# A change to a kernel

A Trainium2 kernel in Tile. Each change is traced through the code before it is run; then its result is given, and at the end why.

## The inputs

From the reference program:

~~~python
D_MODEL = 1024
BATCH = 1
SEQ = 1024
DEPTH = 2
CTX_LEN = 256
GRID_W = 64
N_MIXERS = 3
EPS = 1e-6
D_FF = 4 * D_MODEL
ATTN_HEADS = 8
ATTN_HD = D_MODEL // ATTN_HEADS // 2
ATTN_VD = 2 * ATTN_HD
QK_COLS = ATTN_HEADS * 2 * ATTN_HD
V_COLS = ATTN_HEADS * ATTN_VD
Q_BLOCK = 128
ROPE_BASE = 10000.0
S5_GROUP = 16
S5_GROUPS = D_MODEL // S5_GROUP
S5_STATE = 64
S5_CHUNK = 128
LRU_BW = 256
LRU_WIDTH = ((4 * D_MODEL // 3 + LRU_BW - 1) // LRU_BW) * LRU_BW
LRU_BLOCKS = LRU_WIDTH // LRU_BW
LRU_C = 8.0
CONV_W = 4
CONV_LEFT = 2
kernel_name = "hybrid_diffattn_s5_rglru_ctxprefix"
~~~

The reference program's inputs, by name, type and shape:

~~~text
x: float32 [1, 1024, 1024]
c: float32 [1, 1024]
ctx: float32 [1, 256, 1024]
c_ctx: float32 [1024]
ada_w: float32 [2, 1024, 6144]
ada_b: float32 [2, 6144]
norm_g: float32 [2, 4, 1024]
mlp_w1: float32 [2, 1024, 4096]
mlp_w2: float32 [2, 4096, 1024]
attn_w_qkv: float32 [1, 1024, 3072]
attn_w_o: float32 [1, 1024, 1024]
attn_lambda: float32 [1, 4, 64]
attn_subln: float32 [1, 128]
s5_a_re: float32 [1, 2, 64, 64]
s5_a_im: float32 [1, 2, 64, 64]
s5_b_re: float32 [1, 2, 64, 64, 16]
s5_b_im: float32 [1, 2, 64, 64, 16]
s5_c_re: float32 [1, 2, 64, 16, 64]
s5_c_im: float32 [1, 2, 64, 16, 64]
s5_log_dt: float32 [1, 2, 64]
s5_d: float32 [1, 1024]
s5_w_glu: float32 [1, 1024, 2048]
lru_w_in: float32 [0, 1024, 3072]
lru_conv_w: float32 [0, 4, 1536]
lru_conv_b: float32 [0, 1536]
lru_w_gate: float32 [0, 2, 2, 6, 256, 256]
lru_b_gate: float32 [0, 2, 2, 1536]
lru_a_param: float32 [0, 2, 1536]
lru_w_out: float32 [0, 1536, 1024]
~~~

## The kernel

This version passes the check below. Parts that the changes do not touch are left out, as marked.

~~~python
import numpy as np
import concourse.bass as bass
import concourse.tile as tile
from concourse import mybir
F32 = mybir.dt.float32
F32R = mybir.dt.float32r
I32 = mybir.dt.int32
AF = mybir.ActivationFunctionType
ALU = mybir.AluOpType
AX = mybir.AxisListType
KB = 256
EPS = 1e-6
# ... lines 13 to 52 left out
class Prog:
    def __init__(self, tc, I, out, dbg=None, stop=None):
        self.tc, self.nc, self.I, self.out = tc, tc.nc, I, out
# ... lines 56 to 72 left out
    def bank(self, i, n=512):
        return self.PS[:, i * 512 : i * 512 + n]
# ... lines 75 to 81 left out
    def drain(self):
        while self.bg:
            self.step()
    def stages(self, fns, gap=None):
        at = max([self.epi_at] + [at + len(f) for at, f in self.epi]) if gap is None else self.epi_at
# ... lines 87 to 97 left out
    def mm3(self, out, ah, al, bh, bl, first, last, **kw):
        mm = self.nc.tensor.matmul
        mm(out, ah, bh, start=first, stop=False, **kw)
        mm(out, ah, bl, start=False, stop=False, **kw)
        mm(out, al, bh, start=False, stop=last, **kw)
    def split(self, hi, lo, src, lo_eng=None):
        self.nc.scalar.activation(hi, src, AF.Copy)
# ... lines 105 to 109 left out
    def rms(self, src, junk):
        st = self.stat.next()
        self.nc.scalar.activation(junk, src, AF.Square, scale=1.0 / 32, accum_out=st[:, 0:1])
        self.nc.gpsimd.tensor_scalar(st[:, 1:2], st[:, 0:1], EPS, 1.0, ALU.add, ALU.mult)
        self.rsqrt(st[:, 2:3], st[:, 1:2])
        return st[:, 2:3]
    def setup(self):
        nc, I = self.nc, self.I
# ... lines 118 to 124 left out
        rows, rows2, rows3 = self.fv(0, 128), self.fv(0.5, 128)[0:96], self.fv(1, 128)[0:64]
# ... lines 126 to 134 left out
        self.dma(rows[0:8, :], I["c"].rearrange("o (k p) -> (o k) p", p=128))
        self.dma(rows[8:16, :], I["c_ctx"].rearrange("(k p) -> k p", p=128))
        b = self.misc.next()
        nc.tensor.transpose(b[:, 0:16], rows[0:16, :], self.ident[0:16, 0:16])
# ... lines 139 to 192 left out
    def ada_half_products(self, ws, l, seg, half, acc, t=None):
# ... lines 194 to 198 left out
        if t is None:
            t = self.adat[:, 0:128]
            nc.scalar.activation(t, acc, AF.Copy)
# ... lines 202 to 243 left out
    def to_feature(self, tiles, A, B, hi, lo, banks, tmps, k, eng=None, act=False):
        nc = self.nc
        b = banks.next()
        n = 128 * len(tiles)
        for i, t in enumerate(tiles):
# ... lines 249 to 257 left out
    def v_norm(self, g):
        tiles = []
# ... lines 260 to 262 left out
        for x in xs:
            for sl in range(2):
                r = self.rms(x[:, sl], self.f0(4.5, 1024))
                self.nc.gpsimd.tensor_scalar(x[:, sl], x[:, sl], r, 1.0, ALU.mult, ALU.mult)
                tiles.append(x[:, sl])
        return tiles
    def phase_v(self):
        nc, I = self.nc, self.I
# ... lines 271 to 274 left out
        banks = [Ring([self.bank(i) for i in b]) for b in ((4, 6), (4, 6, 7), (4, 6, 7))]
        proj = Ring([self.bank(i) for i in range(4)])
# ... lines 277 to 289 left out
        def feature(g, k, eng=None):
            m = 1 if g == 2 else 0
            self.to_feature(tiles[g], A[:, m], B[:, m], self.hT[g][0], self.hT[g][1], banks[g], tmps[g], k, eng, k % 2 == 1)
# ... lines 293 to 295 left out
        def out(b, nb, g, i):
            kt = (2 + 4 * g + i) if g < 2 else i
            s = stg.next()
            nc.scalar.activation(s[:, 0], b, AF.Copy)
# ... lines 300 to 303 left out
        tiles = [self.v_norm(0)]
        acc = self.bank(5)
        for half in range(2):
            for seg in (1, 0):
                self.ada_half(0, seg, half, self.bank(5 if seg else 7))
# ... lines 309 to 318 left out
        tiles.append(self.v_norm(1))
# ... lines 320 to 324 left out
        tiles.append(self.v_norm(2))
        raws = load(Ring([self.f0(32.5, 1024), self.f0(36.5, 1024)]), 1, (3, 2))
        tok = [(g, i) for g in range(3) for i in range(len(self.G_TILES[g]))]
        for nb in range(2):
            for n, (g, i) in enumerate(tok[4 * (1 - nb) :]):
                if nb == 0 and n < 2:
                    for k in range(4 * n, 4 * n + 4):
                        feature(2, k)
                b = proj.next()
                ks = range(7, -1, -1) if (nb, n) in ((0, 5), (1, 0)) else range(8)
                for k in ks:
                    product(b, g, i, k, ks)
                if nb == 0 and n == 1:
                    raws += load(Ring([self.fv(0, 1024), self.fv(4, 1024)]), 1, (1, 0))
                elif nb == 0 and n == 5:
                    weights(raws, range(3, -1, -1), [None] * 4)
                out(b, nb, g, i)
                if nb and n == 1:
                    queries = self.b_start()
                if nb and n:
                    next(queries, None)
                self.step(6 if nb and n else 7)
        self.drain()
        for _ in queries:
            pass
    def proj_weights(self, h, T):
        wq = self.I["attn_w_qkv"][0].rearrange("(k p) n -> p k n", p=128)
        raw = shaped(self.raw.next(), (8, 128))
        self.dma(raw, wq[:, :, 1024 * T + 128 * h : 1024 * T + 128 * h + 128])
        wt = []
        def split(half):
            hi, lo = self.wr.next()
            self.split(hi, lo, raw[:, 4 * half : 4 * half + 4], self.nc.gpsimd)
            wt.extend((hi[:, j], lo[:, j]) for j in range(4))
            return wt
        return split
    def proj_group(self, h, T, g, wt):
        nc = self.nc
        n, c0 = self.G_TOK[g], (256, 768, 0)[g]
        b = self.qb.next()[:, 0:n]
        scale = 1.0 if T else -0.125
        t = slice(c0 - 256, c0 + 256)
        hT = self.hT[g]
        q, sw, qc, s = self.rq, self.rs, self.rc, self.stg[:, :, 0:n]
        def product(k):
            return lambda: self.mm3(b, wt[k][0], wt[k][1], hT[0][:, k], hT[1][:, k], k == 0, k == 7)
        def out():
            dst = self.Kd if T else self.Qd
            self.dma(dst[h % 2, :, :, c0 : c0 + n].rearrange("l p n -> p l n"), s.bitcast(F32))
        def direct():
            nc.scalar.activation(s[:, 0], b, AF.Copy, scale=scale)
            nc.vector.scalar_tensor_tensor(s[:, 1], b, scale, s[:, 0].bitcast(F32), ALU.mult, ALU.subtract)
            out()
        def evac():
            nc.scalar.activation(q, b, AF.Copy, scale=scale)
            nc.vector.scalar_tensor_tensor(qc, b, scale, self.cosT[:, t], ALU.mult, ALU.mult)
            for j in range(4):
                self.dma(sw[32 * j : 32 * j + 32], q[32 * (j ^ 1) : 32 * (j ^ 1) + 32])
        def sine():
            nc.gpsimd.tensor_tensor(sw, sw, self.sinT[:, t], ALU.mult)
        def add():
            nc.vector.tensor_tensor(qc, qc, sw, ALU.add)
        def store():
            self.split(s[:, 0], s[:, 1], qc)
            out()
        return [product(k) for k in range(8)], [direct] if g == 2 else [evac, None, sine, add, store]
    def lam_setup(self):
        nc, I = self.nc, self.I
        t, pr = self.fv(0, 256), self.fv(1, 2, 64)
        self.dma(t, I["attn_lambda"].rearrange("o a b -> o (a b)").to_broadcast((128, 256)))
        t4 = shaped(t, (2, 2, 64))
        nc.vector.tensor_tensor(pr, t4[:, :, 0], t4[:, :, 1], ALU.mult)
        st = self.lamc = self.cst.tile([128, 12], F32, name="lamc")
        nc.vector.tensor_reduce(st[:, 0:2], pr, AX.X, ALU.add)
        nc.scalar.activation(st[:, 2:4], st[:, 0:2], AF.Exp)
        nc.scalar.activation(st[:, 4:6], st[:, 2:4], AF.Ln)
        nc.vector.tensor_tensor(st[:, 4:6], st[:, 0:2], st[:, 4:6], ALU.subtract)
        nc.vector.tensor_scalar(st[:, 4:6], st[:, 4:6], 1.0, None, ALU.add)
        nc.vector.tensor_tensor(st[:, 2:4], st[:, 2:4], st[:, 4:6], ALU.mult)
        nc.vector.tensor_tensor(st[:, 6:7], st[:, 3:4], st[:, 2:3], ALU.subtract)
        nc.vector.tensor_scalar(st[:, 6:7], st[:, 6:7], -0.2, None, ALU.add)
        self.neglam = st[:, 6:7]
        self.dma(st[:, 7:8], I["attn_subln"].rearrange("o e -> e o"))
        nc.vector.tensor_scalar(st[:, 7:8], st[:, 7:8], 0.8, None, ALU.mult)
        self.sg = st[:, 7:8]
        self.ones = st[:, 8:9]
        nc.vector.memset(self.ones, 1.0)
# ... lines 412 to 432 stand in the diff
            for t in range(2):
                for c in range(2):
                    i = 512 * t + 1024 * c
                    ts(p[c][:, 256 * t : 256 * t + 256], self.PS[:, i : i + 256], 1.0, None, ALU.mult, ALU.min,
                       accum_out=sm[:, 2 * t + c : 2 * t + c + 1])
        else:
            for c in range(2):
                ts(p[c], self.PS[:, 1280 * c : 1280 * c + 1280], 1.0, None, ALU.mult, ALU.min, accum_out=sm[:, c : c + 1])
    def exps(self, u, c, p, sm, s0, sn):
        nc = self.nc
        if u == 0:
            for t in range(2):
                x = p[c][:, 256 * t : 256 * t + 256]
                nc.scalar.activation(x, x, AF.Exp, bias=sm[:, 2 * t + c : 2 * t + c + 1], scale=-1.0,
                                     accum_out=(sn if c else s0)[:, t : t + 1])
        else:
            nc.scalar.activation(p[c], p[c], AF.Exp, bias=sm[:, c : c + 1], scale=-1.0,
                                 accum_out=sn[:, 0:1] if c else s0[:, u + 1 : u + 2])
    def combine(self, u, p, s0, sn):
        v = self.nc.vector
        for t in range(2 if u == 0 else 1):
            q = t if u == 0 else u + 1
            v.reciprocal(sn[:, 2:3], sn[:, t : t + 1])
            v.scalar_tensor_tensor(sn[:, 3:4], s0[:, q : q + 1], sn[:, 2:3], self.neglam, ALU.mult, ALU.mult)
            k = slice(256 * t, 256 * t + 256) if u == 0 else slice(0, 1280)
            v.scalar_tensor_tensor(p[0][:, k], p[1][:, k], sn[:, 3:4], p[0][:, k], ALU.mult, ALU.add)
    def w_part(self, u, w, n, tb):
        if u == 0:
            for kt in range(2):
                for t in range(2):
                    self.nc.tensor.transpose(tb[:, 256 * kt + 128 * t : 256 * kt + 128 * t + 128],
                                             w[:, 256 * t + 128 * kt : 256 * t + 128 * kt + 128], self.ident)
            return shaped(tb, (2, 256)), self.wT[0][:, 0:2], self.wT[1][:, 0:2]
        k0, k1 = ((0, 4), (4, 6), (6, 10))[n]
        for kt in range(k0, k1):
            self.nc.tensor.transpose(tb[:, 128 * (kt - k0) : 128 * (kt - k0) + 128],
                                     w[:, 128 * kt : 128 * kt + 128], self.ident)
        qs = slice(128 * ((u - 1) % 2), 128 * ((u - 1) % 2) + 128)
        return shaped(tb[:, 0 : 128 * (k1 - k0)], (k1 - k0, 128)), self.wT[0][:, k0:k1, qs], self.wT[1][:, k0:k1, qs]
    def w_evac(self, tb, hi, lo, direct):
        nc = self.nc
        if direct:
            nc.scalar.activation(hi, tb, AF.Copy)
            nc.vector.tensor_tensor(lo, tb, hi.bitcast(F32), ALU.subtract)
        else:
            m, n = tb.shape[1:]
            t = shaped(self.wraw.next()[:, 0 : m * n], (m, n))
            nc.scalar.activation(t, tb, AF.Copy)
            nc.gpsimd.tensor_scalar(hi, t, 1.0, 0.0, ALU.mult, ALU.add)
            nc.gpsimd.tensor_tensor(lo, t, hi.bitcast(F32), ALU.subtract)
    def manual(self):
        nc = self.nc
        return self.tc.manual_schedule(engines={nc.tensor.engine, nc.vector.engine, nc.scalar.engine, nc.gpsimd.engine})
    AHEAD = {0: ((1, 2), (1, 0)), 2: ((1, 1),), 3: ((0, 2),), 5: ((0, 0),), 7: ((0, 1),)}
    def b_start(self):
        self.rq, self.rs, self.rc = self.fv(0, 512), self.fv(2, 512), self.fv(4, 512)
        self.cosT, self.sinT = self.wv(8, 1024), self.wv(12, 1024)
        self.raw = Ring([self.wv(0, 1024), self.wv(4, 1024)])
        self.wr = Ring([(self.rv(4 * i, 4, 128), self.rv(4 * i + 2, 4, 128)) for i in range(3)])
        self.stg = self.rv(12, 2, 512)
        self.qb = Ring([self.bank(i) for i in (4, 5)])
        splits = [self.proj_weights(0, 1), self.proj_weights(0, 0)]
        self.dma(self.cosT, self.I["cos_t"])
        self.dma(self.sinT, self.I["sin_t"])
        post = []
        for split, T in zip(splits, (1, 0)):
            split(0)
            wt = split(1)
            for g in (2, 0, 1):
                products, rest = self.proj_group(0, T, g, wt)
                for f in products:
                    f()
                for f in post:
                    f()
                rest[0]()
                post = rest[2:]
                yield
        for f in post:
            f()
    def phase_b(self):
        nc, mm = self.nc, self.nc.tensor.matmul
# ... lines 514 to 523 left out
        pb = self.bank(6)
        loaded = {}
        def load_k(h, c):
            K = loaded[h, "k", c] = self.rv(0, 1280) if (h, c) == (7, 1) else Kr.next()
            for k0, k1 in ((0, 256), (256, 1280)):
                self.dma(K[:, k0:k1].bitcast(F32), self.Kd[h % 2, c, :, k0:k1])
# ... lines 530 to 533 left out
        def load_q(h, pair):
            Q = Qr.next()
            cols = slice(256 * pair, 256 * pair + 256)
            self.dma(Q.bitcast(F32), self.Qd[h % 2, :, :, cols].rearrange("l p n -> p l n"))
            loaded[h, pair] = Q
        def values(h, pair):
            V = loaded[h, "v"]
            last = 2 if pair == 0 else 10
            for kt in range(last):
                self.mm3(pb[:, 0:256], V[0][:, kt], V[1][:, kt], self.wT[0][:, kt], self.wT[1][:, kt],
                         kt == 0, kt == last - 1)
        hst = self.fv(7, 3, 8, 10)
        def pair_out(h, pair):
            d = o7[pair % 2] if h == 7 else o
            nc.scalar.activation(d, pb[:, 0:256], AF.Copy)
# ... lines 549 to 551 left out
        def pair_sums(h, pair):
            for i in range(2):
                mm(pb[:, 256 + i : 257 + i], sq[:, 128 * i : 128 * i + 128], self.ones, start=True, stop=True)
            nc.scalar.activation(hst[:, 1, h, 2 * pair : 2 * pair + 2], pb[:, 256:258], AF.Copy)
# ... lines 556 to 563 left out
        def norm_rows(h):
            nc.tensor.transpose(pb[0:10, 384:512], hst[:, 2, h], self.ident)
            rT = nrb[0:10, 0:128]
            nc.scalar.activation(rT, pb[0:10, 384:512], AF.Copy)
# ... lines 568 to 589 left out
        diag, ones = self.fv(3, 2, 128), self.fv(0, 128)
        def norm7(pair):
# ... lines 592 to 599 left out
            def norm():
                mm(b, ones, diag.rearrange("p a b -> p (a b)"), start=True, stop=True)
# ... lines 602 to 615 left out
        def beside7(u):
            if u == 0:
                self.oT = self.hgroups()
                nc.vector.memset(ones, 1.0)
            if u < 2:
                wsplit6(u + 1)
            for g, k0, k1 in {0: ((2, 0, 6),), 1: ((0, 0, 3),), 2: ((0, 3, 6),), 3: ((1, 0, 3),), 4: ((1, 3, 6),)}.get(u, ()):
                c0 = (256, 768, 0)[g]
                for j in range(2):
                    self.dma(self.oT[g][j][:, k0:k1].bitcast(F32),
                             self.on[k0:k1, j, :, c0 : c0 + self.G_TOK[g]].rearrange("k p n -> p k n"))
        def wo_group(i):
            g = 2 if i > 7 else i // 4
            c0 = 128 * (i - self.G_TILES[g][0])
            b = self.bank(i - 6 if 6 < i < 8 else 7)
# ... lines 631 to 633 left out
            def out():
                wsum = wsums.next()
                nc.scalar.activation(wsum, b, AF.Copy)
# ... lines 637 to 639 left out
        self.qb = Ring([self.bank(7)])
# ... lines 641 to 646 left out
        prev, todo, sums, post, tail, run7 = None, [], [], [], [], []
# ... lines 648 to 658 left out
        with self.manual():
            for n in range(72 + 5):
# ... lines 661 to 665 left out
                parts = 3 if prev and prev[1] else 1 if prev else 0
# ... lines 667 to 670 left out
                if front:
                    K = loaded[h, 'k', 0], loaded[h, 'k', 1]
                    pair = (u + 1) // 2
                    Q = loaded[h, pair]
# ... lines 675 to 686 left out
                    self.scores(u, Q, K)
# ... lines 688 to 707 left out
                for part in range(3):
                    if part < parts:
                        tb = pb[:, 256:512] if part == 1 else self.bank(7 if part == 2 and not groups else 5)
                        t = self.w_part(prev[1], prev[2], part, tb)
                        ready.append((*t, part == 0))
                    if not late or part == 2:
                        evac()
                    if part == 1:
                        next_post()
                    if front and part < 2:
                        self.exps(u, part, p, sm, s0, sn)
                    if front and part == 1:
                        self.combine(u, p, s0, sn)
                    if late and part == 1:
                        evac()
                    if part == 0:
# ... lines 724 to 728 left out
                    if part == (2 if n < 73 else 0):
                        while sums and sums[0][0] <= n:
                            sums.pop(0)[1]()
                    for f in fills[part]:
# ... lines 733 to 797 left out
    def s5_prep(self):
        nc, I = self.nc, self.I
# ... lines 800 to 866 left out
        def to_cols(rows, T, c0, n):
            for i in range(0, n, 4):
                b = self.misc.next()
                m = min(4, n - i)
                for j in range(m):
                    nc.tensor.transpose(b[:, 128 * j : 128 * j + 128],
                                        rows[:, i + j].rearrange("p a b -> p (a b)"), self.ident)
                nc.scalar.activation(T[:, :, c0 + i : c0 + i + m], b[:, 0 : 128 * m].rearrange("p (c x) -> p x c", c=m),
                                     AF.Copy)
# ... lines 876 to 951 left out
    def s5_tables(self, o, w, acc, acc2):
        nc, I = self.nc, self.I
        v, tt = nc.vector, nc.vector.tensor_tensor
        ins = [(y(x, 4, 34), y(x + 0.5625, 4, 32), y(x + 1.0625, 4, 32))
# ... lines 956 to 965 left out
        def load(i):
            x0 = 4 * todo[i]
            for dst, src in zip(ins[i % 3], (self.tpd, self.tcd, self.tbd)):
                self.dma(dst, src[:, x0 : x0 + 4])
        def matrices(i):
            (tp, tc_, tb_), W, XT, q = ins[i % 3], Wr[i % 2], XTr[i % 2], todo[i]
# ... lines 972 to 981 left out
        def products(i):
            tb_, W, XT, Xs, q = ins[i % 3][2], Wr[i % 2], XTr[i % 2], Xr[i % 2], todo[i]
# ... lines 984 to 986 left out
            nc.scalar.activation(Xs.rearrange("p x n -> p (x n)"), acc, AF.Copy)
# ... lines 988 to 993 left out
            nc.scalar.activation(Ks[:, q % 2], acc2[:, 0:128], AF.Copy)
# ... lines 995 to 1027 left out
    def s5_phases(self, o):
# ... lines 1029 to 1033 left out
        def fill(T, n, first):
            nc.gpsimd.memset(T[:, :, 0], 0)
            g(T[:, :, 1], first, T[:, :, 0], ALU.add)
# ... lines 1037 to 1055 left out
    def phase_c(self):
        nc, I = self.nc, self.I
        t = [self.fv(4 * i, 1024) for i in range(10)]
        tmps = Ring([self.fv(40, 512), self.fv(42, 512)])
        G = [self.fv(44, 1024), self.fv(48, 1024)]
# ... lines 1061 to 1064 left out
        yb = Ring([self.bank(i) for i in range(4)])
        tb = Ring([self.bank(5), self.bank(6)])
        order = (2, 0, 1)
        def finish(g, i, y):
# ... lines 1069 to 1071 left out
            def s0():
                self.tile_dma(x0, i, x)
                st = self.stat.next()
                nc.scalar.activation(b, y, AF.Square, scale=1.0 / 32, accum_out=st[:, 1:2])
                nc.scalar.activation(b, a, AF.Square, scale=1.0 / 32, accum_out=st[:, 0:1])
                nc.vector.tensor_tensor(b, y, G[m][:, 512:1024], ALU.mult)
                nc.gpsimd.tensor_scalar(st[:, 0:1], st[:, 0:1], st[:, 1:2], EPS, ALU.add, ALU.add)
                self.rsqrt(st[:, 2:3], st[:, 0:1])
                nc.gpsimd.tensor_tensor(a, a, G[m][:, 0:512], ALU.mult)
                r[0] = st[:, 2:3]
# ... lines 1082 to 1086 left out
            def s3():
                nc.scalar.activation(t[i], x, AF.Copy, scale=r[1])
# ... lines 1089 to 1098 left out
        for nb in range(2):
# ... lines 1100 to 1107 left out
            for g in order:
                for i in self.G_TILES[g]:
# ... lines 1110 to 1112 left out
                    k0 = 0 if nb else 6
                    for k in range(k0, 8):
                        self.mm3(y, hh[:, k], hl[:, k], wt[k][0], wt[k][1], k == k0, k == 7)
# ... lines 1116 to 1124 left out
    PRODUCTS = (("A11", "B11", "P"), ("S1", "T1", "R"), ("S2", "T2", "P"), ("S4", "B22", "R"), ("S3", "T3", "P"),
                ("A12", "B21", "Q"), ("A22", "T4", "P"))
    def second_group(self, feature, tmps, off):
        raw = {}
        def one(k):
# ... lines 1130 to 1141 left out
        self.stages([lambda k=k, f=f: f(k) for i in range(4) for k, f in ((i, one), (i + 4, one), (i, sums))])
# ... lines 1143 to 1159 left out
    def product(self, b, a, x, first, last, **kw):
        ah, al = (shaped(a[:, j], (4, 128)) for j in range(2))
        for k in range(4):
            self.mm3(b, ah[:, k], al[:, k], x[0][:, k], x[1][:, k], first and k == 0, last and k == 3, **kw)
# ... lines 1164 to 1194 left out
    def pair_products(self, w, B, mb, tmps, emit):
# ... lines 1196 to 1198 left out
        sums = {"S4": ("S2", 0, 1), "S3": ("S1", 1, 1), "A12": ("A11", 0, 0)}
        for n, x, bank in self.PRODUCTS:
            b = banks[bank]
            self.product(b, w[n], B[x], n in ("A11", "S1", "A12"), True, skip_group_check=True)
            if n in kept:
                nc.scalar.activation(kept[n], b, AF.Copy)
# ... lines 1205 to 1217 left out
    def down(self, y, acc, hid, w, first, parts=1):
# ... lines 1219 to 1223 left out
        if first:
            nc.scalar.activation(acc, y, AF.Copy)
            return
        m = 1024 // parts
# ... lines 1228 to 1232 left out
    def mlp0_head(self):
        B = self.B = self.blocks()
        raw, ring = Ring([self.wv(8 + 2 * i, 512) for i in range(4)]), Ring([self.rv(48 + 4 * i, 2, 512) for i in range(4)])
        mb = Ring([self.bank(i) for i in (4, 7, 0, 1, 2, 3)])
# ... lines 1237 to 1250 left out
    def mlp0_up(self):
# ... lines 1252 to 1254 left out
        acc, mb = self.bank(3), Ring([self.bank(i) for i in (0, 1, 2, 4, 5, 6, 7)])
# ... lines 1256 to 1272 left out
        self.drain()
    def mlp0_start(self):
# ... lines 1275 to 1283 left out
        self.yb = Ring([self.PS[:, x : x + 1024] for x in (2048, 3072, 0)])
        self.bg = [self.s5_phases(40), self.s5_tables(40, 0, self.bank(3), self.bank(2))]
# ... lines 1286 to 1301 left out
    def mlp0_group(self, q, g, after):
        for n, i in enumerate(self.G_TILES[g]):
# ... lines 1304 to 1306 left out
            after(i)
    def mlp0_down(self):
# ... lines 1309 to 1313 left out
        self.drain()
# ... lines 1315 to 1331 left out
    def mlp0_rows(self, m):
        rd = lambda x: self.view(self.RD, x, (1024,)).bitcast(F32)
        rows = [self.wv(12, 1024), rd(24), rd(28)] if m else [self.wv(x, 1024) for x in (0, 4, 8)]
        for t, (l, seg) in zip(rows, ((0, 5), (1, 1), (1, 0))):
            self.row_bc(t, l, seg, m)
        self.m0rows = rows
# ... lines 1338 to 1357 left out
    def m0_tile(self, i):
        nc = self.nc
        v, pool = nc.vector, nc.gpsimd
        G, A, B = self.m0rows
        y, junk = self.yacc[i], self.PS[:, 1024:2048]
        x, w = self.m0_buffers(i)
        st = self.tl.next()
        ms, r = (st[:, j : j + 1] for j in range(2))
        def squares(row, eng):
            nc.scalar.activation(junk, y, AF.Square, scale=1.0 / 32, accum_out=ms)
            eng.tensor_tensor(w, y, row, ALU.mult)
        def first():
# ... lines 1370 to 1382 left out
        return [first, root, residual, second, root, modulate]
    def rms2(self, src, eps=EPS):
        nc = self.nc
        st = self.stat.next()
        for h in range(2):
            nc.scalar.activation(self.bank(3), src[:, 512 * h : 512 * h + 512], AF.Square, scale=1.0 / 32,
                                 accum_out=st[:, h : h + 1])
        nc.gpsimd.tensor_scalar(st[:, 0:1], st[:, 0:1], st[:, 1:2], eps, ALU.add, ALU.add)
        self.rsqrt(st[:, 2:3], st[:, 0:1])
        return st[:, 2:3]
    def s5(self):
        nc = self.nc
        v, act, pool, mm = nc.vector, nc.scalar, nc.gpsimd, nc.tensor.matmul
# ... lines 1396 to 1425 left out
        def trig(n, d):
# ... lines 1427 to 1430 left out
            act.activation(Pc, Pc, AF.Copy, scale=-2.0, bias=1.0)
        def xbank(n, d, j):
            b = 1024 * ((4 * n + 2 * d + j) % 3)
            return self.PS[:, b : b + 1024]
        def inputs(n, d):
            X = slots[n % 2][0] if n else shaped(x_first, (2, 4, 192))
            cols = slice(0, 160) if d == 0 else slice(32, 192)
            for j in range(2):
                b = xbank(n, d, j)
                for i in range(4):
                    o = 512 * (i // 2) + 160 * (i % 2)
                    mm(b[:, o : o + 160], X[:, d, i, 64 * j : 64 * j + 128], U[:, 4 * n + i, cols], start=True, stop=True)
# ... lines 1443 to 1450 left out
        def decay(n, d):
            x0 = 64 * d + 4 * n
            act.activation(rs[d][n % 2][:, :, 1:160], bcast(r8[:, x0 : x0 + 4], 2, 159), AF.Copy)
# ... lines 1454 to 1463 left out
        def outputs(n):
            X, W1, T, W2, _ = slots[n % 2]
            for i in range(4):
                o = self.bank(6 + n % 2)[:, 128 * i : 128 * i + 128]
                mm(o, U[:, 4 * n + i, 32:160], T[:, i], start=True, stop=False)
                for d in range(2):
                    for j, W in enumerate((W1, W2)):
                        mm(o, cs[d][n % 2][j][:, i], W[:, d, i], start=False, stop=d == 1 and j == 1)
# ... lines 1472 to 1474 left out
        def tr_out(kb, g, b):
            hi, lo = gT[g][0][:, kb], gT[g][1][:, kb]
            act.activation(hi, b, AF.Copy, scale=0.5)
# ... lines 1478 to 1484 left out
        with self.manual():
            act.activation(U[:, :, 160:192], U[:, :, 0:32], AF.Copy)
# ... lines 1487 to 1495 left out
            for n in range(19):
                run, m = n < 16, n - 2
                gelu = 0 <= m < 16
                bank, other = self.bank(6 + n % 2), self.bank(7 - n % 2)
                y = shaped(bank, (4, 8, 16))
# ... lines 1501 to 1522 left out
                if gelu:
                    act.activation(u, u, AF.Copy, bias=1.0)
# ... lines 1525 to 1546 left out
                for i, (a, b) in enumerate(mods):
                    if n == b:
                        self.ada_half_products(halves[i % 2 if i > 2 else 0], 1, 2 + i // 2, i % 2, self.PS[:, 1856:1984])
                if n + 1 < 16:
                    phase(n + 1, 1)
                if 3 <= n < 19:
                    tr((n - 3) // 2, 1 - n % 2, bank)
# ... lines 1554 to 1560 left out
            tr_out(7, 1, bank)()
    def glu(self):
        nc, I = self.nc, self.I
        wr = Ring([self.rv(4 * i, 2, 512) for i in range(14)])
        y1 = [self.fv(4 * i, 1024) for i in range(8)]
        G = self.fv(32, 1024)
        for _ in self.rows_out(1, self.bank(3)):
# ... lines 1568 to 1571 left out
        yb = Ring([self.bank(i) for i in (0, 1, 2, 4)])
# ... lines 1573 to 1575 left out
        for g in range(2):
# ... lines 1577 to 1596 left out
            if g == 0:
                self.glu_done(0, y1, G, spare, tmps, Ring([self.bank(6), self.bank(7)]))
        self.advance()
        self.glu_done(1, y1, G, [self.fv(36, 1024)] + spare[1:], tmps, Ring([self.bank(3)]))
    def glu_done(self, g, y1, G, xs, tmps, tb):
        nc = self.nc
        A, B = self.modc[:, 1, 4, 0], self.modc[:, 1, 3, 0]
        def finish(t, x):
# ... lines 1605 to 1614 left out
            def s3():
                nc.scalar.activation(y, y, AF.Copy, scale=r[1])
            self.stages((s0, s1, s2, s3), 1)
        tiles = range(4 * g, 4 * g + 4)
        for t, x in zip(tiles, xs):
            finish(t, x)
        feature = lambda k, tmps: self.to_feature([y1[t] for t in tiles], A, B, *self.hT[g], tb, tmps, k, act=k % 2 == 1)
# ... lines 1622 to 1625 left out
    RUNS = ((0, True), (1, True), (0, False), (1, False), (0, False), (1, True), (0, False))
    def mlp1_up(self):
# ... lines 1628 to 1632 left out
        mb = Ring([self.bank(i) for i in banks])
        ft, st = Ring([self.fv(2 * i, 512) for i in range(16)]), Ring([self.fv(32 + 2 * i, 512) for i in range(5)])
# ... lines 1635 to 1643 left out
        def sums(p, i):
            tt, a = nc.gpsimd.tensor_tensor, lambda j, g: kept[p, j, g]
            t = kept[p, i] = st.next()
# ... lines 1647 to 1681 left out
    def mlp1_start(self):
        free = self.banks1[:4]
        self.sets = [[self.bank(i) for i in x] for x in (free, [i for i in range(8) if i not in free])]
# ... lines 1685 to 1687 left out
        self.K = None
# ... lines 1689 to 1695 left out
    def mlp1_load(self, s):
# ... lines 1697 to 1702 left out
        elif n == 0:
            self.w2_block(self.K[0][fp], fp, 0, 0)
            if fp > 11:
                self.w2_block(self.K[0][fp - 12], fp - 12, 0, 0)
        elif n in (2, 5):
            self.w2_block(self.K[1][fp], fp, 1, 1 if n == 2 else 0)
        self.raws[s] = a, b
    def mlp1_prep(self, s):
# ... lines 1711 to 1713 left out
        if s >= 4:
            k1, k3 = (k[fp] for k in self.K)
            if n == 1:
                tt(k1, b, k1, ALU.subtract)
            elif n in (2, 6):
                tt(k1, k3, k1, ALU.subtract)
            elif n == 4:
                tt(k3, k3, b, ALU.subtract)
            b = k3 if n in (3, 4, 5) else k1
        self.ops[s] = self.halves(a, self.slots.next()), self.halves(b, self.slots.next())
    def mlp1_down(self):
        nc = self.nc
        v, act = nc.vector, nc.scalar
        self.K = [[self.view(k, 2 * j, (512,)) for j in range(16)] for k in (self.K1, self.K3)]
# ... lines 1728 to 1732 left out
        def products(s, t):
            n, fp = divmod(s, 16)
            a, w = self.ops[s]
            bank, new = self.RUNS[n]
            tk = slice(128 * t, 128 * t + 128)
            self.mm3(self.sets[bank][t], a[:, 0, tk], a[:, 1, tk], w[:, 0], w[:, 1], new and fp == 0, fp == 15,
                     skip_group_check=True)
        def evac(n, t):
            b = self.sets[self.RUNS[n][0]][t]
            dst = (C[t][:, lo], C[4 + t][:, hi], C[t][:, hi], C[t][:, hi], C[4 + t][:, hi], C[t][:, lo], None)[n]
            if n < 3:
                act.activation(dst, b, AF.Copy)
# ... lines 1745 to 1767 left out
    def mlp1_done(self, t, y, b, late=None):
        nc = self.nc
        act, v, pool = nc.scalar, nc.vector, nc.gpsimd
        G, x, st, junk = self.end[0], self.xs.next(), self.stat.next(), self.sets[1]
        hs = slice(0, 512), slice(512, 1024)
        self.dma(x, self.xc[t])
        act.activation(junk[t % 4], y[:, hs[1]], AF.Square, scale=1.0 / 32, accum_out=st[:, 1:2])
# ... lines 1775 to 1777 left out
        first = y[:, hs[0]] if b is None else b
        act.activation(junk[t % 4], first, AF.Square, scale=1.0 / 32, accum_out=st[:, 0:1])
        pool.tensor_scalar(st[:, 0:1], st[:, 0:1], st[:, 1:2], EPS, ALU.add, ALU.add)
        self.rsqrt(st[:, 2:3], st[:, 0:1])
        r = st[:, 2:3]
        out = self.out[0].rearrange("(c t) d -> t c d", t=8)[t]
        if late:
            v.tensor_tensor(y[:, hs[0]], first, G[:, hs[0]], ALU.mult)
# ... lines 1786 to 1792 left out
    def run(self):
        tc = self.tc
        pool = lambda name, **kw: tc.tile_pool(name=name, bufs=1, **kw)
        with pool("cst") as self.cst, pool("psp", space=bass.MemoryType.PSUM) as psp, \
             pool("drp", space=bass.MemoryType.DRAM) as drp, pool("hp") as hp:
            dt = lambda name, *shape: drp.tile(list(shape), F32, name=name)
            self.PS = psp.tile([128, 4096], F32, name="PS")
# ... lines 1800 to 1816 left out
            self.misc = Ring([self.bank(i) for i in range(6, 8)])
# ... lines 1818 to 1869 left out
            with pool("k1") as k1, pool("k3") as k3, pool("f5") as fp, pool("r5") as rp:
                self.K1, self.K3 = k1.tile([128, 32 * KB], F32, name="K1"), k3.tile([128, 32 * KB], F32, name="K3")
# ... lines 1872 to 1902 left out
~~~

## The check

Each version is built for the chip and then run in the instruction-level simulator with its race detector on. The run must end, and the outputs must be finite and agree with the reference within bounds. A version can fail by a data race, a semaphore race, a deadlock, NaN or inf, wrong values, a read of memory that it has not written, or a refusal by the build. The simulator fills memory that was never written with NaN and refuses most reads of bytes that still belong to an earlier tile. Tile gives a tile its slot at its first write; tiles of one tag take their slots in the order in which the code first writes them, while other ready work may be reordered; a deadlock over slots is found when the kernel is built. The race detector takes semaphore waits and drains, with what follows from them, as order. Queue order serves between TensorE's matmuls and transposes, except in the row-tile case below; on another engine it does not order a compute instruction's write after an earlier compute instruction's read, whatever the distance. It also counts as data races, when nothing orders them, two engines on one PSUM bank and 32-partition quadrant, reads included; two matmuls from different row tiles of one tiling mode into one bank and quadrant; and two Pool instructions in which different Q7 cores both read or both write the same 16 partitions, the cores being counted from each operand's start partition. A wait on an engine's compute instruction covers its earlier compute instructions. Most reads of SBUF or PSUM bytes last written under another tensor's name are refused, padding included.

## Change 1, to the kernel above

~~~diff
--- before.py
+++ after.py
@@ -412,21 +412,26 @@
     TERMS = ((0, 0), (0, 1), (1, 0))
     def scores(self, u, Q, K):
         mm = self.nc.tensor.matmul
-        def tiles(qs, *parts):
+        def tiles(qs, *parts, after=None):
+            last = {}
             for n, (i, j) in enumerate(self.TERMS):
                 for c, k0, k1, o in parts:
                     rows = slice(64 * c, 64 * c + 64)
-                    mm(self.PS[:, o : o + k1 - k0], Q[rows, i, qs], K[j][rows, k0:k1], start=n == 0, stop=n == 2)
+                    x = mm(self.PS[:, o : o + k1 - k0], Q[rows, i, qs], K[j][rows, k0:k1], start=n == 0, stop=n == 2)
+                    if after is not None and n == 0 and (c, k0) == (1, 0):
+                        self.tc.add_manual_dep(x.ins, after.ins.name, mybir.DependencyInfo(
+                            mybir.DependencyClass.Sync, mybir.DependencyReason.DATA), reason="one bank, two row tiles")
+                    last[c] = x
+            return last
         if u == 0:
             for t in range(2):
                 tiles(slice(128 * t, 128 * t + 128), (0, 0, 256, 512 * t), (1, 0, 256, 1024 + 512 * t))
             return
         qs = slice(128 * ((u - 1) % 2), 128 * ((u - 1) % 2) + 128)
         part = lambda c, k0, k1: (c, k0, k1, 1280 * c + k0)
-        tiles(qs, part(0, 1024, 1280), part(1, 256, 512))
-        self.nc.tensor.drain()
+        first = tiles(qs, part(0, 1024, 1280), part(1, 256, 512))[0]
         tiles(qs, part(0, 0, 512), part(1, 768, 1280))
-        tiles(qs, part(0, 512, 1024), part(1, 512, 768), part(1, 0, 256))
+        tiles(qs, part(0, 512, 1024), part(1, 512, 768), part(1, 0, 256), after=first)
     def maxima(self, u, p, sm):
         ts = self.nc.vector.tensor_scalar
         if u == 0:
~~~

### Trace

1. Hunk by hunk. (a) `tiles` gains a keyword `after` and a dict `last`. Each matmul result is bound to `x` and stored by `c`. The PSUM addresses, operands and start/stop flags keep their values. (b) When `after` is set, the matmul with `n == 0 and (c, k0) == (1, 0)` gets a manual dependency of class Sync naming `after.ins.name`. (c) The u > 0 path loses `self.nc.tensor.drain()`, keeps `first = tiles(...)[0]`, and passes `after=first` to the third call. The tensor touched is `self.PS`, columns 0 to 2559, banks 0 to 4. No pool tag or shape changes.

2. Addresses for u > 0, from `part = lambda c, k0, k1: (c, k0, k1, 1280 * c + k0)`, with 512 columns per bank:
 - Call 1: (0, 1024, 1280) writes columns 1024:1280, bank 2, rows 0:64. (1, 256, 512) writes 1536:1792, bank 3, rows 64:128.
 - Call 2: (0, 0, 512) writes 0:512, bank 0. (1, 768, 1280) writes 2048:2560, bank 4.
 - Call 3: (0, 512, 1024) writes 512:1024, bank 1. (1, 512, 768) writes 1792:2048, bank 3. (1, 0, 256) writes 1280:1536, bank 2, rows 64:128.
 Bank 2 is the only bank that both row tiles write. Bank 3 is written twice, both times from rows 64:128.

3. What did the drain protect? The PSUM page of the Trainium skill says that two TensorE writes from different row tiles of one tiling mode into one bank and quadrant collide, and queue order does not separate them. The pair is call 1's three matmuls at 1024:1280 against call 3's three at 1280:1536. Banks 0, 1, 3 and 4 each have one row tile, so queue order serves there.

4. Does the new edge pick the right ends? Call 1 issues n=0: c0, c1; n=1: c0, c1; n=2: c0, c1. `last[0]` is assigned three times and ends as the n=2, c=0 matmul, the last row-tile-0 write to bank 2. `first` is that matmul. In call 3 the n=0 trip issues (0,512), (1,512), (1,0). Only the last matches `(1, 0)`, and it is the first row-tile-1 write to bank 2. The n=1 and n=2 matmuls at 1280:1536 carry no edge, but they come after the waiting matmul in the same in-order stream, so its wait stands before them. Waiting on the n=2 matmul also covers n=0 and n=1 of call 1, since matmuls complete in program order. The ends are right.

5. Which way does the edge point? If `x` were the one waited for, the earlier matmul would wait on a later one and hang. The documented form is from-instruction, then the name of the to-instruction. The companion helper "adds a NoSync edge to `ins` from each instruction" that must queue behind it. So the from side is the later, dependent one. Here from is `x.ins` and to is `after.ins.name`, traced earlier. The edge points backwards in trace order and forms no cycle.

6. Is a semaphore wait really made between two instructions of one engine? Ordinary pairs of TensorE instructions get queue order only. This edge is declared `DependencyClass.Sync`, not NoSync, and the stage that assigns waits emits one when the required tick is ahead of the observed tick. Nothing makes PE observe its own call 1 completion earlier: the six matmuls of call 2 wait for no PE result. The wait should therefore be emitted on PE's own semaphore, with the increment attached to the matmul, which is a completion signal. The printed lines cannot exclude that the builder drops a same-engine Sync edge on PE. In that case bank 2 would be raced. This remains the main uncertainty.

7. Can that wait deadlock? The awaited matmul was issued at least eight matmuls earlier on the same queue and depends on nothing later. PE reaches the wait, the earlier matmul completes, and the increment arrives. No cycle exists, and the increments of one engine come in order, so no second source can meet the wait.

8. Do the has_written bits survive? Call 3's (1, 0, 256) with `start=n == 0` clears the bits of bank 2. The call 1 group there ended at n=2 and, with the wait, has landed; its data is not cleared. In bank 3, (1, 512, 768) starts after (1, 256, 512) has issued its n=2, and matmuls complete in order. In call 3 the interleaved groups sit in banks 1, 3 and 2, one open group each. Values are unchanged.

9. What of unit to unit? After unit u, bank 2's last writer is row tile 1. The next unit's first matmul writes bank 2 from row tile 0 (u+1 > 0). Between them `maxima` on VectorE reads `self.PS[:, 1280 * c : 1280 * c + 1280]` for c = 0 and 1, both touching bank 2. Those reads wait for the PE writes, and the next PE write waits for the reads, by the bank-level tracking between engines. For u == 0, bank 2 gets only c=1 (`1024 + 512 * t`, t=0), and banks 0 and 1 only c=0. The following u = 1 write again comes after the u = 0 `maxima` reads. The removed drain sat inside one unit and did not form this order.

10. Did other work lean on the drain? `w_part` transposes, `values` and `pair_sums` contract over 128 partitions into banks 5, 6 and 7, so no 64-row pair shares their banks. The transpose of `hst` also uses all 128 rows. Lines 568 to 589 and 688 to 707 are left out, so a use of small row tiles in them cannot be judged. Reads by other engines carry their own semaphores.

11. Are the new names legal? `self.tc` is set in `__init__`, and `mybir` is imported. `last` is returned before the u == 0 path discards it. `tiles(...)[0]` finds key 0, because call 1 has a c=0 part. `after` follows `*parts`, so it is keyword-only and is passed so. That the matmul returns an object with `.ins`, and that manual edges are accepted inside `self.manual()`, is not shown by the printed lines. The dependency form matches the documented one apart from the class.

12. Weighing. The one pair needing more than queue order is bank 2, columns 1024:1280 from rows 0:64 against 1280:1536 from rows 64:128. The line closing it is the Sync edge from `x.ins` to `after.ins.name`. It lands on the first writer of the second set and names the last writer of the first. Nothing else in the printed code used the drain. The remaining risk is a builder that elides a same-engine wait, which would show as a PSUM data race; a build refusal ranks below it. The forecast is that the version passes.

Verdict before the run: it passes the check (chance of passing: 77 in 100).

### Result

The version failed with a data race.

~~~text
PsumBankConflict: PSUM bank conflict (core 0): PE WRITE(PS_66) and the earlier PE WRITE(PS_66) both use PSUM bank 2, partitions 0-31, and nothing orders them: the earlier instruction is PE instruction #1091 and engine PE is only synchronized with PE instructions through #1062. PSUM collision: two Tensor Engine matmuls from different row tiles (stationary operands at SBUF partitions 0 and 64, tiling mode 64x128) write the same PSUM bank quadrant (partitions 0-127 and 0-127) without ordering. The PE array runs different row tiles of one tiling mode concurrently; on trn2 this is NRT error 1004 (PSUM_COLLISION) at 4 or more fp32 columns per matmul and silently wrong sums at 1-2 columns.
Prior Instruction I-1918 :  PE Matmult out=[dt.float32@PS_66_set+1024:[[4096, 128], [1, 256]]] in=[dt.float32r@R1_1811_set+1024:[[5120, 64], [1, 256]], dt.float32r@R0_105_set+13824:[[15104, 64], [1, 128]]] start_tensor_calc=False stop_tensor_calc=True tile_size=(64, 128) tile_position=(0, 0) 
Current Instruction I-1928 :  PE Matmult out=[dt.float32@PS_66_set+1280:[[4096, 128], [1, 256]]] in=[dt.float32r@R1_1811_set+327680:[[5120, 64], [1, 256]], dt.float32r@R0_105_set+980224:[[15104, 64], [1, 128]]] start_tensor_calc=True stop_tensor_calc=False tile_size=(64, 128) tile_position=(64, 0) 
~~~

## Trying a fix

Step 6 already named this fault. I-1918 is the awaited n=2 write at +1024 and I-1928 the (1, 0) write at +1280. PE #1091 is unwaited, with PE synchronized only through #1062, so the Sync edge gave no wait. A drain before I-1928 is needed.

~~~diff
--- before.py
+++ after.py
@@ -413,15 +413,11 @@
     def scores(self, u, Q, K):
         mm = self.nc.tensor.matmul
-        def tiles(qs, *parts, after=None):
-            last = {}
+        def tiles(qs, *parts, guard=False):
             for n, (i, j) in enumerate(self.TERMS):
                 for c, k0, k1, o in parts:
                     rows = slice(64 * c, 64 * c + 64)
-                    x = mm(self.PS[:, o : o + k1 - k0], Q[rows, i, qs], K[j][rows, k0:k1], start=n == 0, stop=n == 2)
-                    if after is not None and n == 0 and (c, k0) == (1, 0):
-                        self.tc.add_manual_dep(x.ins, after.ins.name, mybir.DependencyInfo(
-                            mybir.DependencyClass.Sync, mybir.DependencyReason.DATA), reason="one bank, two row tiles")
-                    last[c] = x
-            return last
+                    if guard and n == 0 and (c, k0) == (1, 0):
+                        self.nc.tensor.drain()
+                    mm(self.PS[:, o : o + k1 - k0], Q[rows, i, qs], K[j][rows, k0:k1], start=n == 0, stop=n == 2)
         if u == 0:
             for t in range(2):
@@ -430,7 +426,7 @@
         qs = slice(128 * ((u - 1) % 2), 128 * ((u - 1) % 2) + 128)
         part = lambda c, k0, k1: (c, k0, k1, 1280 * c + k0)
-        first = tiles(qs, part(0, 1024, 1280), part(1, 256, 512))[0]
+        tiles(qs, part(0, 1024, 1280), part(1, 256, 512))
         tiles(qs, part(0, 0, 512), part(1, 768, 1280))
-        tiles(qs, part(0, 512, 1024), part(1, 512, 768), part(1, 0, 256), after=first)
+        tiles(qs, part(0, 512, 1024), part(1, 512, 768), part(1, 0, 256), guard=True)
     def maxima(self, u, p, sm):
         ts = self.nc.vector.tensor_scalar
~~~

The drain stands directly before the first row-tile-1 write to bank 2, so all three call 1 writes at 1024:1280 have finished, while call 2 and two matmuls of call 3 are issued ahead of it. Banks 0, 1, 3 and 4 keep one row tile each. The drain falls inside open groups but changes no has_written bit. The small risk is its placement by the scheduler; the kernel already drained in this function, one call earlier. Chance of passing: 93 in 100.

The patched version passed the check.

The run confirms that a drain directly before the (1, 0, 256) matmul satisfies the check; the patched version was not run on a chip. It cures the race but over-orders: the drain also waits for call 2 and two matmuls of call 3, and the targeted edge is given up. "A drain before I-1928 is needed" is too strong: any wait covering I-1918 and placed before I-1928 would serve.

## Why change 1 failed

Queue order does not separate two TensorE writes from different row tiles of one tiling mode in one bank and quadrant, and Tile adds no wait of its own between two TensorE accesses to one PSUM bank of one tile. `self.nc.tensor.drain()` between calls 1 and 2 had given the order, and the Sync edge put in its place gave no wait. The message does not show why the edge gave none. A chip would be harmed if the two writes overlapped, which the run does not show: the Trainium skill's PSUM page gives error 1004 from 4 fp32 columns; here there are 256.

The trace in hindsight. Step 6 went wrong: "The wait should therefore be emitted on PE's own semaphore". It had just stated that two TensorE instructions get queue order only, then assumed that the word Sync overrides this. The diff shows no explicit wait, no increment and no second engine between call 1 and call 3, and it deletes the drain, the one real ordering instruction. The known default should have been taken as the result and the pair of step 3 as raced. Step 7 then reasoned about a wait that did not exist, and steps 8 and 12 leaned on it ("with the wait, has landed"; "The line closing it is the Sync edge").

Steps 2 and 3 hold on banks and pair, and step 4 on the edge's ends; its "so its wait stands before them" falls with step 6. Step 6 did name the right fallback, a race in bank 2, but ranked it as residual.

To carry over. Two TensorE writes from different row tiles of one tiling mode into one PSUM bank and quadrant need a drain, or a wait that covers the first, between them. A recorded dependency serves only if it yields such a wait; the Sync-class edge alone gave none here.
